# A change to a kernel

A Trainium2 kernel in raw Bass. Each change is traced through the code before it is run; then its result is given, and at the end why.

## The inputs

From the reference program:

~~~python
D_MODEL = 1024
BATCH = 1
SEQ = 256
DEPTH = 2
GRID_W = 64
CTX_LEN = 256
HEADS_A = 4
HD_A = 64
VD_A = 2 * HD_A
WIDTH_A = HEADS_A * VD_A
HEADS_B = 4
KV_HEADS_B = 2
REP_B = HEADS_B // KV_HEADS_B
HD_B = 64
WIDTH_B = HEADS_B * HD_B
WINDOW = 128
BLOCK = 128
CONV_CH = 256
CONV_K = 31
MIX_WIDTH = WIDTH_A + WIDTH_B + CONV_CH
SEG_QA = HEADS_A * 2 * HD_A
SEG_KA = HEADS_A * 2 * HD_A
SEG_VA = HEADS_A * VD_A
SEG_QB = HEADS_B * HD_B
SEG_KB = KV_HEADS_B * HD_B
SEG_VB = KV_HEADS_B * HD_B
SEG_UC = 2 * CONV_CH
IN_WIDTH = SEG_QA + SEG_KA + SEG_VA + SEG_QB + SEG_KB + SEG_VB + SEG_UC
SPLIT_POINTS = (SEG_QA,
                SEG_QA + SEG_KA,
                SEG_QA + SEG_KA + SEG_VA,
                SEG_QA + SEG_KA + SEG_VA + SEG_QB,
                SEG_QA + SEG_KA + SEG_VA + SEG_QB + SEG_KB,
                SEG_QA + SEG_KA + SEG_VA + SEG_QB + SEG_KB + SEG_VB)
N_EXPERTS = 16
N_GROUPS = 4
EXPERTS_PER_GROUP = N_EXPERTS // N_GROUPS
TOP_K = 2
def setup_inputs(seed: int = 0) -> dict:
    key = jax.random.key(seed)
    ks = jax.random.split(key, 24)
    D = D_MODEL
    def nrm(k, shape, s):
        return jax.random.normal(k, shape, jnp.float32) * s
    return {
        'x': nrm(ks[0], (BATCH, SEQ, D), 1.0),
        'c': nrm(ks[1], (BATCH, D), 1.0),
        'ctx': nrm(ks[2], (BATCH, CTX_LEN, D), 1.0),
        'c_ctx': nrm(ks[3], (D,), 1.0),
        'w_ada': nrm(ks[4], (DEPTH, D, 6 * D), 0.5 * D ** -0.5),
        'b_ada': nrm(ks[5], (DEPTH, 6 * D), 0.02),
        'g_mix': 1.0 + nrm(ks[6], (DEPTH, D), 0.05),
        'w_in': nrm(ks[7], (DEPTH, D, IN_WIDTH), D ** -0.5),
        'diff_lambda': nrm(ks[8], (DEPTH, 4, HD_A), 0.1),
        'diff_norm_g': 1.0 + nrm(ks[9], (DEPTH, VD_A), 0.05),
        'attn_sink': nrm(ks[10], (DEPTH, HEADS_B), 0.5),
        'conv_w': nrm(ks[11], (DEPTH, CONV_K, CONV_CH), CONV_K ** -0.5),
        'conv_b': nrm(ks[12], (DEPTH, CONV_CH), 0.02),
        'conv_ln_g': 1.0 + nrm(ks[13], (DEPTH, CONV_CH), 0.05),
        'conv_ln_b': nrm(ks[14], (DEPTH, CONV_CH), 0.02),
        'w_out': nrm(ks[15], (DEPTH, MIX_WIDTH, D), MIX_WIDTH ** -0.5),
        'g_ffn': 1.0 + nrm(ks[16], (DEPTH, D), 0.05),
        'router_w': nrm(ks[17], (D, N_EXPERTS), D ** -0.5),
        'router_bias': nrm(ks[18], (N_EXPERTS,), 0.01),
        'w1': nrm(ks[19], (DEPTH, N_EXPERTS, D, EXPERT_FF), D ** -0.5),
        'w3': nrm(ks[20], (DEPTH, N_EXPERTS, D, EXPERT_FF), D ** -0.5),
        'w2': nrm(ks[21], (DEPTH, N_EXPERTS, EXPERT_FF, D), EXPERT_FF ** -0.5),
        'g_final': 1.0 + nrm(ks[22], (D,), 0.05),
    }
def setup_inputs(seed=0):
    import zlib
    import numpy as np
    out = dict(_drawn_inputs(seed))
    spreads = {}
    factors = {'diff_lambda': 2.881,
     'attn_sink': 25.563,
     'conv_b': 6.345,
     'conv_ln_g': 3.389,
     'conv_ln_b': 8.0,
     'diff_norm_g': 3.422}
    for name, (base, spread) in spreads.items():
        noise = np.random.default_rng([zlib.crc32(name.encode()), seed]).standard_normal(out[name].shape)
        drawn = base * np.exp(spread * noise) if base else spread * noise
        out[name] = jnp.asarray(drawn.astype(out[name].dtype))
    for name, factor in factors.items():
        out[name] = (out[name] * factor).astype(out[name].dtype)
    return out
~~~

## The kernel

This version passes the check below. Parts that the changes do not touch are left out, as marked.

~~~python
import itertools
import math
from contextlib import ExitStack
import concourse.bass as bass
import numpy as np
from concourse import mybir
P = 128
D = 1024
KD = D // P
S_LAT = 256
S_CTX = 256
TOK = S_LAT + S_CTX
TILES = TOK // P
DEPTH = 2
GRID_W = 64
HD = 64
BLK_A, BLK_B = 4, 2
# ... lines 18 to 22 left out
E_N, E_G, E_F = 16, 4, 512
SLOT = 32
SLOT_BITS = SLOT.bit_length() - 1
NG = P // SLOT
NW = D // NG
NCH = NW // P
BMAX = 2 * TOK // SLOT + E_N
# ... lines 30 to 34 left out
NO_ROW = 1 << 20
# ... lines 36 to 39 left out
RING = 6
GROUPS = 3
EXTRA = 3 * GROUPS - RING
# ... lines 43 to 47 left out
C_I4 = C_I16 + 16
C_TOK = C_I4 + 4
# ... lines 50 to 56 left out
C_W = C_SINK + DEPTH * 4
def routed(l):
    return TOK if l < DEPTH - 1 else S_LAT
# ... lines 60 to 113 left out
        nq = TILES if l == 0 else 2
# ... lines 115 to 208 left out
    last = {j[0]: j for j in in_jobs(l)}
# ... lines 210 to 229 left out
    nq = units[-1][0] + 1
# ... lines 231 to 267 left out
    nq = TILES if l == 0 else 2
# ... lines 269 to 272 left out
def hybrid_moe_kernel(nc, A):
    fp32, i32 = mybir.dt.float32, mybir.dt.int32
    ALU, ACT, AX = mybir.AluOpType, mybir.ActivationFunctionType, mybir.AxisListType
    PLAN, USES = bank_plan()
    ctx = ExitStack()
    with ctx:
        def sb(name, shape, dt=fp32):
            return ctx.enter_context(nc.sbuf_tensor(name, shape, dt))
        def sem(name):
            return ctx.enter_context(nc.semaphore(name))
        def sems(name, n):
            return [sem(f"{name}_{k}") for k in range(n)]
        ring = sb("ring", [P, RING, KD, CHUNK])
        HT = sb("HT", [P, KD, TOK])
        XG = sb("XG", [P, TILES + 2, D])
        X = XG[:, 0:TILES]
        gate = XG[:, TILES:TILES + 2]
        cst = sb("cst", [P, C_W])
# ... lines 291 to 300 left out
        AB = sb("AB", [P, DEPTH, 2, 2, KD])
        FA = sb("FA", [P, 2, 2, KD])
# ... lines 303 to 317 left out
        AW = 2560 + 2 * 3072 + 1024 + 1144 + 1024 + 3840
        area = sb("area", [P, AW])
        at = [0]
        def cut(width, start=None):
            if start is not None:
                at[0] = start
            piece = area[:, at[0]:at[0] + width]
            at[0] += width
            assert at[0] <= AW, at[0]
            return piece
# ... lines 328 to 337 left out
        WM = [piece[:, 0:KD * 2 * E_N].rearrange("p (k c e) -> p k c e", k=KD, c=2) for piece in (area[:, at[0]:at[0] + KD * 2 * E_N], acc[:, 0])]
        O = [cut(BLK * P), area[:, ZP_AT:ZP_AT + BLK * P]]
# ... lines 340 to 342 left out
        def mst_of(key):
            l_, q = key
            if l_ == 0:
                return gate[:, 0 if q == 0 else 1, 0:CHUNK]
            return bias12[:, 1] if key == LATE else acc[:, 0 if q == 0 else 1, 0:CHUNK]
        YS = cut(TILES * D, 0).rearrange("p (t d) -> p t d", t=TILES)
# ... lines 349 to 355 left out
        rows_in = area[:, ROWS_AT:at[0]]
# ... lines 357 to 359 left out
        hn = cut(2 * D, 0).rearrange("p (b d) -> p b d", b=2)
        H2 = cut(TILES * D, 3 * D).rearrange("p (t d) -> p t d", t=TILES)
        at[0] += 2 * D
# ... lines 363 to 372 left out
        m2 = cut(2 * 16).rearrange("p (t g b) -> p t g b", g=E_G, b=2)
        s2 = cut(2 * 16).rearrange("p (t g b) -> p t g b", g=E_G, b=2)
        grp, geq, gcd, gone, v4, s4, rank4 = (cut(16).rearrange("p (t g) -> p t g", g=E_G) for _ in range(7))
        is4 = cut(2 * 16).rearrange("p (k t g) -> p k t g", k=2, g=E_G)
        pv, pe_, gt, eq = (cut(RW).rearrange("p (t a b) -> p t a b", a=4, b=4) for _ in range(4))
        gm, cm = (cut(TILES) for _ in range(2))
        w2k = cut(2 * TILES).rearrange("p (k t) -> p k t", k=2)
        wsum = cut(TILES)
        rkf = cut(2 * TILES).rearrange("p (k t) -> p k t", k=2)
        rki = cut(2 * TILES).bitcast(i32).rearrange("p (k t) -> p k t", k=2)
        ji = cut(2 * TILES).bitcast(i32).rearrange("p (k t) -> p k t", k=2)
        pi = cut(2 * TILES).bitcast(i32).rearrange("p (k t) -> p k t", k=2)
# ... lines 385 to 391 stand in the diff
        gidx = [cut(1).bitcast(i32) for _ in range(2)]
        sidx = [cut(1).bitcast(i32) for _ in range(2)]
        xg = cut(2 * NW)
        xs = cut(NW)
        YM_AT = at[0]
        xT = cut(NW, 0).rearrange("p (a s) -> p a s", a=NCH)
        sg = cut(NW)
        gg = cut(NW)
        gT = cut(NCH * 64).rearrange("p (c s) -> p c s", c=NCH)
        ym = cut(2 * NW)
        EX_AT = max(at[0], 2816)
        PO = cut(2 * TILES * P, 0).rearrange("p (a s) -> p a s", s=P)
        CO = cut(2 * TILES * CB).rearrange("p (a c) -> p a c", c=CB)
        RH = cut(2 * TILES * 2 * CB).rearrange("p (a w c) -> p a w c", w=2, c=CB)
        assert at[0] <= EX_AT
        UNIT = KD * CHUNK
# ... lines 408 to 415 stand in the diff
        modD = nc.dram_tensor("mod_rows", [DEPTH, 2, 6 * D], fp32).ap()
        h2D = [nc.dram_tensor(f"h2_rows_{l}", [routed(l), D], fp32).ap() for l in range(DEPTH)]
        yD = [nc.dram_tensor(f"expert_rows_{l}", [2 * routed(l), D], fp32).ap() for l in range(DEPTH)]
        full = sems("bank_full", 8)
        evict = sems("bank_evicted", 8)
        ring_full = sems("ring_full", RING + EXTRA)
        ring_free = sems("ring_free", RING + EXTRA)
# ... lines 423 to 431 left out
        phase = sem("phase")
        c_in = sem("c_in")
        bias_in = sems("bias_in", 3)
# ... lines 435 to 442 left out
        u_done = sems("logits_scaled", DEPTH)
        sig_done = sems("logit_exps", DEPTH)
# ... lines 445 to 453 left out
        nm_done = sems("negmax", DEPTH)
        pr_done = sems("probs", DEPTH)
        o_ss = sems("head_squares", DEPTH)
        o_rs = sems("head_rstd", DEPTH)
        o_done = sems("heads_normed", DEPTH)
        gate_in = sems("gate_in", DEPTH)
        gate2_in = sem("ffn_gate_in")
        bc_in = sems("ffn_rows_in", DEPTH)
        bc_done = sems("ffn_scale_made", DEPTH)
        x_add = sems("residual_added", DEPTH)
        ss2 = sems("squares2", DEPTH)
        rs2 = sems("rstd2", DEPTH)
        h2_done = sems("h2_made", DEPTH)
        h2_out = sems("h2_stored", DEPTH)
        m_done = sem("choices_made")
        pl_done = sem("slots_made")
        oh_done = sems("slot_choices_made", DEPTH)
        nb_ready = sem("counts_ready")
        gath = [sems(f"tokens_gathered_{l}", 2) for l in range(DEPTH)]
        xs_rdy = sems("tokens_copied", DEPTH)
        xt_full = sems("xT_product", DEPTH)
        xt_rdy = sems("xT_copied", DEPTH)
        gt_full = sems("gT_product", DEPTH)
        gt_rdy = sems("gT_copied", DEPTH)
        w13_full = sems("w13_product", DEPTH)
        si_rdy = sems("silu_made", DEPTH)
        g_rdy = sems("hidden_made", DEPTH)
        w2_full = sems("w2_product", DEPTH)
        y_rdy = sems("y_copied", DEPTH)
        spare_in = sem("spare_half_in")
# ... lines 484 to 489 stand in the diff
        sidx_set = sems("scatter_rows_set", DEPTH)
        sp_passed = sem("sp_waits_passed")
        pe_passed = sem("pe_waits_passed")
        pool_passed = sem("pool_waits_passed")
        fin_g = sem("final_gain_in")
        fin_o = sem("final_made")
        stored = sem("output_stored")
        def bank(key):
            return ps[:, PLAN[key][0], :]
# ... lines 499 to 512 left out
        def barrier(e, n):
            e.drain().then_inc(phase, 1)
            e.wait_ge(phase, 4 * n)
        def hold(e, semaphore, value, passed):
            e.wait_ge(semaphore, value)
            e.sem_inc(passed, 1)
        def bar(l, k):
            return 2 * l + {2: 1, 5: 2, 6: 3}[k]
        ident = cst[:, C_ID:C_ID + P]
        tri = cst[:, C_TRI:C_TRI + P]
        ones = cst[:, C_ONE:C_ONE + P]
# ... lines 524 to 528 left out
        extra = [HT[:].rearrange("p k t -> p (k t)"), area[:, U7_AT:U7_AT + UNIT]]
        def unit_of_slot(x):
            return ring[:, x] if x < RING else extra[x - RING].rearrange("p (k n) -> p k n", k=KD)
        def is_spare(l, e, turn, w):
            return isinstance(turn, int) and (e, w) == (GROUPS, 0)
        def spare_of(l):
            if l == DEPTH - 1:
                return [XG[:, 2:TILES + 2].rearrange("p t d -> p (t d)").rearrange("p (k n) -> p k n", k=KD)]
            return [piece.rearrange("p (k n) -> p k n", k=KD // 2) for piece in (gate.rearrange("p c d -> p (c d)"), area[:, AW - UNIT // 2:AW])]
# ... lines 538 to 553 left out
        def expert_uses(l, e, x, turn=0):
            return EXPERTS[l][1][x] + e // GROUPS + turn
        def pieces(x):
            return 2 if x == RING + EXTRA - 1 else 1
        def landed(l, e, x, turn=0):
            return 16 * pieces(x) * (expert_uses(l, e, x, turn) + 1)
        def ffn_gain(l):
            return acc.rearrange("p c t -> p (c t)") if l == 0 else gate[:, 1]
        def ffn_rows(l, cnd):
            if l:
                return X[:, 2:4]
            rows = ring[:, EXPERTS[l][0][1][0]].rearrange("p k n -> p (k n)")
            return rows[:, cnd * 2 * D:(cnd + 1) * 2 * D].rearrange("p (v d) -> p v d", v=2)
        w_ada_v = A["w_ada"].rearrange("l (k p) n -> l p k n", p=P)
        w_in_v = A["w_in"].rearrange("l (k p) n -> l p k n", p=P)
        w_out_v = A["w_out"].rearrange("l (k p) n -> l p k n", p=P)
        w13_v = [A[w].rearrange("l e (p k) n -> l e p k n", p=P) for w in ("w1", "w3")]
        w2_v = A["w2"].rearrange("l e (a p k) n -> l e p a k n", p=P, a=2)
        block = ctx.enter_context(nc.Block())
        @block.sync
        def _(sp):
            def load(l, n, src):
                if use(l, n):
                    sp.wait_ge(ring_free[slot(l, n)], use(l, n))
                dst = unit_of_ada(slot(l, n)) if n[0] == "ada" else ring[:, slot(l, n)]
                sp.dma_start(dst, src).then_inc(ring_full[slot(l, n)], 16)
            sp.dma_start(X[:, 0:2], A["x"].rearrange("b (t p) d -> p (b t) d", p=P)).then_inc(x_in, 16)
            sp.dma_start(X[:, 2:4], A["ctx"].rearrange("b (t p) d -> p (b t) d", p=P)).then_inc(x_in, 16)
            for l in range(DEPTH):
                for name in front_units(l):
                    if l and name == ("uc",):
                        sp.wait_ge(y_in[1], 16 * l)
# ... lines 586 to 593 left out
                    if l == 0 and name == ("uc",):
                        sp.dma_start(rows_in[:, late_rows], A["rows"][:, late_rows]).then_inc(par2_in, 16)
                        sp.dma_start(cst[:, late_cst], A["cst"][:, late_cst]).then_inc(cst2_in, 16)
                def load_expert(e, turn, at_e, which=(0, 1, 2)):
                    peeled, last = isinstance(turn, int), l == DEPTH - 1
                    for w in which:
                        x = expert_slots(l, e)[w]
                        if peeled and e == 1 and w == 0 and l == 0:
# ... lines 602 to 607 stand in the diff
                            sp.wait_ge(gath[l][0], 16)
                        n = expert_uses(l, e, x, turn)
                        if not (peeled and e < 2):
                            ey, wy = (e - 1, w + 1) if w < 2 else (e, 0)
                            if peeled:
                                two_ahead = ({(2, 1): (2, 0), (2, 2): (3, 0), (3, 0): (1, 2), (3, 1): (2, 1), (3, 2): (2, 2)},
# ... lines 614 to 616 left out
                            hold(sp, ring_full[y], landed(l, ey, y, turn), sp_passed)
                        if is_spare(l, e, turn, w):
                            sp.wait_ge(h2_done[l] if last else x_add[l], routed(l) // P)
                        elif not isinstance(n, int) or n > 0:
                            hold(sp, ring_free[x], n, sp_passed)
                        src = w13_v[w][l, bass.ds(at_e, 1)].squeeze(0) if w < 2 else w2_v[l, bass.ds(at_e, 1)].squeeze(0)
                        if is_spare(l, e, turn, w) and not last:
                            for a, signal in enumerate((spare_in, ring_full[x])):
                                sp.dma_start(spare_of(l)[a], src[:, KD // 2 * a:KD // 2 * (a + 1)]).then_inc(signal, 16)
                        elif w < 2:
                            sp.dma_start(spare_of(l)[0] if is_spare(l, e, turn, w) else unit_of_slot(x), src).then_inc(ring_full[x], 16)
                        elif pieces(x) == 1:
                            sp.dma_start(w2_of_slot(x), src).then_inc(ring_full[x], 16)
                        else:
                            for a in range(2):
                                sp.dma_start(w2_of_slot(x)[:, a], src[:, a]).then_inc(ring_full[x], 16)
# ... lines 633 to 638 left out
                    load_expert(3, 0, 3, (1, 2))
                else:
                    load_expert(2, 0, 2, (0, 1))
                    load_expert(3, 0, 3, (0,))
                    load_expert(2, 0, 2, (2,))
                    load_expert(3, 0, 3, (1, 2))
# ... lines 645 to 651 stand in the diff
            g = nc.gpsimd
            chain = [0]
            def link(ins):
                chain[0] += 1
                ins.then_inc(pool_chain, 1)
                pool.wait_ge(pool_chain, chain[0])
# ... lines 658 to 663 left out
            def pass_barrier(n):
                pool.sem_inc(phase, 1)
                pool.wait_ge(phase, 4 * n)
            def load_bias(n):
                l_, q = MODS[n]
                for j in range(4):
                    col = (4 * q + j) * CHUNK
                    pool.dma_start(bias_of(n)[32 * j:32 * j + 32, :],
                                   A["b_ada"][l_:l_ + 1, col:col + CHUNK].broadcast_to([32, CHUNK])).then_inc(bias_in[n % 3], 16)
            def store_mod(n):
                l_, q = MODS[n]
                for j in range(4):
                    col = (4 * q + j) * CHUNK
                    pool.dma_start(modD[l_, :, col:col + CHUNK], mst_of(MODS[n])[32 * j:32 * j + 2, :]).then_inc(mod_out[MODS[n]], 16)
            def load_ffn_rows(l):
                if l == 0:
                    x = EXPERTS[l][0][1][0]
                    pool.wait_ge(ring_free[x], EXPERTS[l][1][x])
                for cnd in range(2 if l == 0 else 1):
                    for v in range(2):
                        pool.dma_start(ffn_rows(l, cnd)[:, v], modD[l, cnd:cnd + 1, (3 + v) * D:(4 + v) * D].broadcast_to([P, D])).then_inc(bc_in[l], 16)
                pool.dma_start(ffn_gain(l), A["g_ffn"][l:l + 1, :].broadcast_to([P, D])).then_inc(bc_in[l], 16)
            for l in range(DEPTH):
# ... lines 687 to 690 left out
                if l == 0:
                    for i in range(TILES):
                        pool.wait_ge(ss_done, i + 1)
                        rsqrt(rstd[:, i:i + 1], ss[:, i:i + 1], ms[:, i:i + 1], D).then_inc(rs_done, 1)
                g.memset(zpad[:, :, :, 0:PADC], 0.0)
                g.memset(zpad[:, :, :, PADC + S_LAT:], 0.0).then_inc(pads, 1)
# ... lines 697 to 707 left out
                pass_barrier(bar(l, 2))
# ... lines 709 to 712 left out
                for cnd in range(conds):
                    pool.dma_start(gate[:, cnd], modD[l, cnd:cnd + 1, 2 * D:3 * D].broadcast_to([P, D])).then_inc(gate_in[l], 16)
# ... lines 715 to 726 left out
                for i in range(nq):
                    pool.wait_ge(ss2[l], i + 1)
                    rsqrt(rstd[:, i:i + 1], ss[:, i:i + 1], ms[:, i:i + 1], D).then_inc(rs2[l], 1)
# ... lines 730 to 732 left out
                h2_rows = h2D[l].rearrange("t (q n) -> (t q) n", q=NG)
                y_rows = yD[l].rearrange("t (q n) -> (t q) n", q=NG)
                def gather(n, r, made_=0):
                    if not isinstance(n, int) or n >= 2:
                        hold(pool, xs_rdy[l], n - 1, pool_passed)
# ... lines 738 to 740 left out
                    else:
                        g.tensor_copy(at_, TG[:, bass.ds(n, 1)]).then_inc(gidx_set[l], 1)
                        hold(pool, gidx_set[l], made_ + 1, pool_passed)
                    pool.indirect_dma_start(xg[:, r * NW:(r + 1) * NW], None, h2_rows, bass.IndirectOffsetOnAxis(ap=at_, axis=0),
                                            bounds_check=routed(l) * NG - 1, oob_is_err=False).then_inc(gath[l][r], 16)
                def scatter(m, r):
                    if not isinstance(m, int):
                        hold(pool, scat[l][r], pool.snap(sent) * 8, pool_passed)
                    g.tensor_copy(sidx[r], TS[:, bass.ds(m, 1)]).then_inc(sidx_set[l], 1)
                    hold(pool, sidx_set[l], m + 1, pool_passed)
                    hold(pool, y_rdy[l], m + 2, pool_passed)
                    pool.indirect_dma_start(y_rows, bass.IndirectOffsetOnAxis(ap=sidx[r], axis=0), ym[:, r * NW:(r + 1) * NW], None,
                                            bounds_check=2 * routed(l) * NG - 1, oob_is_err=False).then_inc(scat[l][r], 16)
                for n in range(PEEL):
                    gather(n, n % 2)
                pairs = pool.value_load(nb[0:1, E_N + 1:E_N + 2], min_val=PEEL, max_val=BMAX // 2 + 2)
# ... lines 757 to 764 left out
                        scatter(pool.snap(sent) + r, r)
                    pool.reg_add(sent, sent, 2)
                for r in range(2):
                    scatter(pool.snap(sent) + r, r)
                for r in range(2):
                    hold(pool, scat[l][r], pool.snap(sent) * 8 + 16, pool_passed)
# ... lines 771 to 778 stand in the diff
                if l == DEPTH - 1:
                    barrier(pool, bar(l, 6))
        @block.scalar
        def _(act):
            s = nc.scalar
            act.dma_start(CR[0:8, :], A["c"].rearrange("b (r n) -> (b r) n", n=P)).then_inc(c_in, 16)
            act.dma_start(CR[8:16, :], A["c_ctx"].rearrange("(r n) -> r n", n=P)).then_inc(c_in, 16)
            act.dma_start(ident, A["cst"][:, C_ID:C_ID + P]).then_inc(cst_in, 16)
            act.dma_start(PR, A["rows"][:, 0:P]).then_inc(par_in, 16)
            act.wait_ge(c_in, 32)
            s.activation(CRS[0:16, :], CR[0:16, :], ACT.Silu).then_inc(c_silu, 1)
            def third(l, i):
                act.wait_ge(comb[l], i + 1)
                s.activation(SQ[:, i], X[:, i], ACT.Square, accum_out=ss[:, i:i + 1]).then_inc(ss_done, 1)
            for l in range(DEPTH):
                nq = TILES if l == 0 else 2
                n_ln = TOK if l == 0 else S_LAT
                if l == 0:
                    act.wait_ge(x_in, 32)
                    for t in range(TILES):
                        s.activation(YS[:, t], X[:, t], ACT.Square, accum_out=ss[:, t:t + 1]).then_inc(ss_done, 1)
                def modulated(q):
                    key = ("nT", l, q)
                    wait_made(act, key)
                    cnd, kk = q // 4, 2 * (q % 4)
                    for a in range(2):
                        last = s.activation(HT[:, kk + a, cnd * 256:cnd * 256 + 256], bank(key)[:, a * 256:a * 256 + 256], ACT.Identity,
                                            bias=AB[:, l, cnd, 0, kk + a:kk + a + 1], scale=AB[:, l, cnd, 1, kk + a:kk + a + 1])
# ... lines 807 to 877 left out
                barrier(act, bar(l, 2))
# ... lines 879 to 916 left out
                def second(i):
                    act.wait_ge(x_add[l], i + 1)
                    s.activation(H2[:, i], X[:, i], ACT.Square, accum_out=ss[:, i:i + 1]).then_inc(ss2[l], 1)
# ... lines 920 to 944 left out
                    if st_[0] == "T":
                        columns(st_[1])
                        if st_[1] < nq - 1:
                            store_h2(st_[1])
                act.wait_ge(u_done[l], 1)
                s.activation(e_t[:, 0:nq], e_b[:, 0:nq], ACT.Exp, scale=-1.0).then_inc(sig_done[l], 1)
# ... lines 951 to 963 stand in the diff
                    for i in range(2):
                        act.wait_ge(fin_o, i + 1)
                        act.dma_start(A["out"].rearrange("b (t p) d -> p (b t) d", p=P)[:, i], X[:, i]).then_inc(stored, 16)
                    act.wait_ge(stored, 32)
                    barrier(act, bar(l, 6))
        @block.vector
        def _(dve):
# ... lines 971 to 981 left out
            def late_parameters():
# ... lines 983 to 990 left out
                v.tensor_reduce(lamx[:], DLP, AX.X, ALU.add).then_inc(lam_sum, 1)
                dve.wait_ge(lam_exp, 1)
                for l in range(DEPTH):
                    v.scalar_tensor_tensor(neglam[:, l:l + 1], lamx[:, l, 1:2], -lambda_init(l), lamx[:, l, 0:1], ALU.add, ALU.subtract)
# ... lines 995 to 1002 left out
            def mod_columns(l):
# ... lines 1004 to 1006 left out
                for cnd in range(2):
                    dst = [AB[:, l, cnd, w].rearrange("p (j b) -> p b j", b=4) for w in range(2)]
                    v.tensor_copy(dst[0], cols[:, :, 0:2, cnd])
                    last = v.scalar_tensor_tensor(dst[1], cols[:, :, 2:4, cnd], 1.0, PC[:, l, 0:8].rearrange("p (j b) -> p b j", b=4), ALU.add, ALU.mult)
                taken(last, key)
                dve.drain().then_inc(ab_done, 1)
            def ffn_columns(l, q):
# ... lines 1014 to 1016 left out
                for cnd in range(2):
                    dst = FA[:, q - 1, cnd].rearrange("p (j b) -> p b j", b=4)
                    if q == 1:
                        last = v.tensor_copy(dst, cols[:, :, 2:4, cnd])
                    else:
# ... lines 1022 to 1036 stand in the diff
                    v.tensor_tensor(WM[l][:, :, cnd], rw, FA[:, 0, cnd].unsqueeze(2).to_broadcast([P, KD, E_N]), ALU.mult)
                dve.drain().then_inc(rm_done, 1)
            def logit_bias(l):
                wait_made(dve, ("lb", l))
                taken(v.tensor_copy(LB[:].rearrange("p c e -> p (c e)"), bank(("lb", l))[:, 0:2 * E_N]), ("lb", l))
            for l in range(DEPTH):
                nq = TILES if l == 0 else 2
                conds = nq // 2
                n_ln = TOK if l == 0 else S_LAT
                n_seq = conds
                def normed(t):
                    dve.wait_ge(rs_done, TILES * l + t + 1)
                    v.tensor_scalar(YS[:, t], X[:, t], rstd[:, t:t + 1], None, ALU.mult).then_inc(y_done, 1)
# ... lines 1050 to 1060 left out
                for q in (0, 2) if l else range(4):
                    key = ("nT", l, q)
                    wait_made(dve, key)
                    cnd, kk = q // 4, 2 * (q % 4)
                    for a in range(2):
                        last = v.tensor_scalar(HT[:, kk + a, cnd * 256:cnd * 256 + 256], bank(key)[:, a * 256:a * 256 + 256],
                                               AB[:, l, cnd, 1, kk + a:kk + a + 1], AB[:, l, cnd, 0, kk + a:kk + a + 1], ALU.mult, ALU.add)
# ... lines 1068 to 1075 left out
                def conv_taps():
                    for k in range(KCONV):
                        for c2 in range(2):
                            src = zpad[:, c2, 0:n_seq, k:k + S_LAT]
                            dst = acc[:, c2, 0:n_ln].rearrange("p (s t) -> p s t", s=n_seq)
                            w = CW[:, c2, l * KCONV + k:l * KCONV + k + 1]
                            if k == 0:
                                v.tensor_scalar(dst, src, w, PC[:, l, 9 + c2:10 + c2], ALU.mult, ALU.add)
# ... lines 1084 to 1192 left out
                barrier(dve, bar(l, 2))
# ... lines 1194 to 1223 left out
                def take_o(k):
# ... lines 1225 to 1232 left out
                    if u == BLK - 1 and m == 1:
# ... lines 1234 to 1236 left out
                        v.tensor_reduce(ss4[:, i % 2], G[:, 0].rearrange("p (h d) -> p h d", h=4), AX.X, ALU.add).then_inc(o_ss[l], 1)
# ... lines 1238 to 1241 left out
                def add_half(i, h):
                    cnd = i // 2
# ... lines 1244 to 1289 left out
                def make_h2(i):
                    cnd = i // 2
# ... lines 1292 to 1295 left out
                    v.tensor_tensor(rows, hn[:, i % 2].rearrange("t (p k) -> t p k", k=KD), ffn_rows(l, cnd)[:, 0].rearrange("t (p k) -> t p k", k=KD), ALU.add).then_inc(h2_done[l], 1)
# ... lines 1297 to 1313 left out
                def T3(x_):
                    return x_[:, 0:nq]
                def over(x_, n):
                    return x_[:, 0:nq].unsqueeze(2).to_broadcast([P, nq, n])
                def consts(c0, n):
                    return cst[:, c0:c0 + n].unsqueeze(1).to_broadcast([P, nq, n])
# ... lines 1320 to 1322 left out
                v.reciprocal(T3(e_s), T3(e_s))
                dve.drain()
                v.tensor_tensor(T3(e_b), T3(e_s), rb.unsqueeze(1).to_broadcast([P, nq, E_N]), ALU.add)
                dve.drain()
                four = T3(e_b).rearrange("p t (g e) -> p t g e", e=4)
                v.tensor_tensor(T3(m2), four[:, :, :, 0::2], four[:, :, :, 1::2], ALU.max)
                v.tensor_tensor(T3(s2), four[:, :, :, 0::2], four[:, :, :, 1::2], ALU.add)
                dve.drain()
                v.tensor_tensor(T3(grp), T3(m2)[:, :, :, 0], T3(m2)[:, :, :, 1], ALU.add)
                v.tensor_tensor(T3(geq), T3(s2)[:, :, :, 0], T3(s2)[:, :, :, 1], ALU.max)
                dve.drain()
                v.tensor_tensor(T3(grp), T3(grp), T3(geq), ALU.max)
                dve.drain()
                v.tensor_reduce(gm[:, 0:nq], T3(grp), AX.X, ALU.max)
                dve.drain()
                v.tensor_tensor(T3(geq), T3(grp), over(gm, E_G), ALU.is_ge)
                dve.drain()
                v.scalar_tensor_tensor(T3(gcd), T3(geq), -float(E_G), consts(C_I4, E_G), ALU.mult, ALU.add)
                dve.drain()
                v.tensor_reduce(cm[:, 0:nq], T3(gcd), AX.X, ALU.min)
                dve.drain()
                v.tensor_tensor(T3(gone), T3(gcd), over(cm, E_G), ALU.is_equal)
                dve.drain()
                def by_group(x_):
                    return T3(x_).rearrange("p t (g e) -> p t e g", e=4)
                def along(x_, axis):
                    return T3(x_).unsqueeze(axis).to_broadcast([P, nq, 4, 4])
                lt4 = cst[:, C_LT:C_LT + 16].rearrange("p (a b) -> p a b", a=4).unsqueeze(1).to_broadcast([P, nq, 4, 4])
                v.tensor_tensor(T3(pv), by_group(e_b), along(gone, 2), ALU.mult)
                v.tensor_tensor(T3(pe_), by_group(e_s), along(gone, 2), ALU.mult)
                dve.drain()
                v.tensor_reduce(T3(v4), T3(pv), AX.X, ALU.add)
                dve.drain()
                v.tensor_tensor(T3(eq), along(v4, 2), along(v4, 3), ALU.is_equal)
                v.tensor_tensor(T3(gt), along(v4, 2), along(v4, 3), ALU.is_gt)
                dve.drain()
                v.tensor_tensor(T3(eq), T3(eq), lt4, ALU.mult)
                dve.drain()
                v.tensor_tensor(T3(gt), T3(gt), T3(eq), ALU.add)
                dve.drain()
                v.tensor_reduce(T3(rank4), T3(gt), AX.X, ALU.add)
                dve.drain()
                for k in range(2):
                    v.tensor_scalar(is4[:, k, 0:nq], T3(rank4), float(k), None, ALU.is_equal)
                dve.drain()
                for k in range(2):
                    v.tensor_tensor(T3(oh[k]).rearrange("p t (g e) -> p t g e", e=4), along(gone, 3), is4[:, k, 0:nq].unsqueeze(2).to_broadcast([P, nq, 4, 4]), ALU.mult)
# ... lines 1370 to 1384 stand in the diff
                v.tensor_reduce(w2k[:, :, 0:nq], is4[:, :, 0:nq], AX.X, ALU.add)
                dve.drain()
                v.tensor_tensor(wsum[:, 0:nq], w2k[:, 0, 0:nq], w2k[:, 1, 0:nq], ALU.add)
                dve.drain()
                v.reciprocal(wsum[:, 0:nq], wsum[:, 0:nq])
                dve.drain()
                for k in range(2):
                    v.tensor_tensor(PAY[:, k, 0:nq, 1], w2k[:, k, 0:nq], wsum[:, 0:nq], ALU.mult)
                key = ("rk", l)
                wait_made(dve, key)
                v.tensor_scalar(nbi[:], bank(key)[:, TILES * E_N:(TILES + 1) * E_N], float(SLOT - 1), float(SLOT), ALU.add, ALU.max)
                dve.drain()
                v.tensor_scalar(nb[:, 0:E_N], nbi[:], SLOT_BITS, None, ALU.arith_shift_right)
                dve.drain()
                v.tensor_tensor_scan(off[:, 1:E_N + 1], nb[:, 0:E_N], cst[:, C_LT + 16:C_LT + 16 + E_N], 0.0, ALU.add, ALU.add)
                dve.drain()
                v.tensor_copy(nb[:, E_N:E_N + 1], off[:, E_N:E_N + 1])
                taken(v.scalar_tensor_tensor(T3(e_t), off[:, 0:E_N].unsqueeze(1).to_broadcast([P, nq, E_N]), float(SLOT),
# ... lines 1403 to 1405 left out
                for k in range(2):
                    v.tensor_tensor(e_2[:, k, 0:nq], T3(e_t), T3(oh[k]), ALU.mult)
                dve.drain()
                v.tensor_scalar(nb[:, E_N + 1:E_N + 2], nbi[:, 0:1], 1, None, ALU.arith_shift_right)
                v.tensor_reduce(rkf[:, :, 0:nq], e_2[:, :, 0:nq], AX.X, ALU.add)
# ... lines 1411 to 1414 left out
                v.tensor_scalar(pi[:, :, 0:nq], rki[:, :, 0:nq], SLOT - 1, None, ALU.bitwise_and)
                dve.drain()
                for k in range(2):
                    v.tensor_tensor(CO[:, k * nq:(k + 1) * nq], ji[:, k, 0:nq].unsqueeze(2).to_broadcast([P, nq, CB]), consts(C_COL, CB), ALU.is_equal)
                dve.drain()
                for k in range(2):
                    v.tensor_tensor(PO[:, k * nq:(k + 1) * nq], pi[:, k, 0:nq].unsqueeze(2).to_broadcast([P, nq, P]), consts(C_SLOT, P), ALU.is_equal)
                    for w in range(2):
# ... lines 1423 to 1428 stand in the diff
                taken(v.tensor_copy(TW[:], bank(key)[:, CB:2 * CB]), key)
                dve.drain()
                v.tensor_scalar(TG[:], TS[:], NG * NO_ROW + NG * routed(l) - 1, None, ALU.bitwise_and)
                dve.drain().then_inc(pl_done, 1)
                dve.drain().then_inc(nb_ready, 1)
                dve.sem_inc(y_rdy[l], 1)
                blocks = dve.value_load(nb[0:1, E_N:E_N + 1], min_val=E_N, max_val=BMAX)
                def copy_xT(b):
                    hold(dve, xt_full[l], b + 1, dve_passed)
                    v.tensor_copy(xT.rearrange("p a s -> p (a s)"), ps[:, B_XT, 0:NW]).then_inc(xt_rdy[l], 1)
                def copy_x(n):
                    if isinstance(n, int):
                        dve.wait_ge(gath[l][n % 2], 16 * (n // 2) + 16)
                        at_ = n % 2 * NW
                    else:
                        hold(dve, gath[l][0], 16 * ((n + 2) // 2), dve_passed)
                        hold(dve, gath[l][1], 16 * ((n + 1) // 2), dve_passed)
                        at_ = n % 2 * NW
                    v.tensor_copy(xs, xg[:, bass.ds(at_, NW)]).then_inc(xs_rdy[l], 1)
                def copy_y(m):
                    hold(dve, w2_full[l], m + 1, dve_passed)
                    if isinstance(m, int):
                        if m >= 2:
                            dve.wait_ge(scat[l][m % 2], 16 * (m // 2))
# ... lines 1453 to 1459 stand in the diff
                    v.scalar_tensor_tensor(gg[0:64, :].rearrange("s (c p) -> s p c", c=NCH), sg[0:64, :].rearrange("s (p c) -> s p c", c=NCH),
                                           TW[0:64, bass.ds(b, 1)], ps[64:P, B_W13, 0:NW].rearrange("s (p c) -> s p c", c=NCH),
                                           ALU.mult, ALU.mult).then_inc(g_rdy[l], 1)
                    if not isinstance(b, int) or b:
                        copy_y(b - 1)
# ... lines 1465 to 1470 stand in the diff
                for b in range(PEEL):
                    step(b)
                copied = dve.alloc_register(f"dve_blocks_{l}")
                dve.reg_mov(copied, PEEL - 1)
                with dve.Fori(PEEL, blocks) as b:
                    step(b)
# ... lines 1477 to 1483 stand in the diff
                    dve.wait_ge(fin_g, 16)
                    for i in range(2):
                        dve.wait_ge(rs_done, TILES * DEPTH + i + 1)
                        v.scalar_tensor_tensor(X[:, i], X[:, i], rstd[:, i:i + 1], GFIN, ALU.mult, ALU.mult).then_inc(fin_o, 1)
                if l == DEPTH - 1:
                    barrier(dve, bar(l, 6))
        @block.tensor
        def _(pe):
# ... lines 1492 to 1528 left out
            def ada_part(l, q, k):
# ... lines 1530 to 1538 left out
                if k == KD - 1:
                    made(last, key)
                    pe.drain().then_inc(ring_free[x], 1)
                elif k % 2:
                    last.then_inc(ring_free[x], 1)
# ... lines 1544 to 1546 left out
            for l in range(DEPTH):
# ... lines 1548 to 1552 left out
                def columns_of(q):
# ... lines 1554 to 1557 left out
                    cnd, kk = q // 4, 2 * (q % 4)
# ... lines 1559 to 1590 left out
                for x_, job in enumerate(jobs):
# ... lines 1592 to 1617 left out
                    if x_ == len(jobs) - 1 or jobs[x_ + 1][0] != seg:
                        pe.drain().then_inc(ring_free[slot(l, (seg,))], 1)
# ... lines 1620 to 1642 left out
                barrier(pe, bar(l, 2))
# ... lines 1644 to 1654 left out
                for st_ in attention_steps(l):
# ... lines 1656 to 1690 left out
                    elif what == "O":
# ... lines 1692 to 1696 left out
                        c0, w = (u * P, P) if u < BLK_A else (512 + (u - BLK_A) * HD, HD)
# ... lines 1698 to 1726 left out
                for st_ in route_steps(l):
                    if st_[0] == "W":
                        for k in range(KD):
                            out_part(*st_[1:], k)
                        pe.drain().then_inc(ring_free[slot(l, ("out", st_[2]))], 1)
# ... lines 1732 to 1758 left out
                def gT_product(b, free=()):
                    hold(pe, g_rdy[l], b, pe_passed)
                    for c in range(NCH):
                        last = t_.transpose(ps[:, B_GT, c * 64:(c + 1) * 64], gg[0:64, c * P:(c + 1) * P], ident[0:64, 0:64])
                        if c < min(len(free), NCH - 1):
                            last.then_inc(ring_free[free[c]], 1)
                    last.then_inc(gt_full[l], 1)
                    for x in free[NCH - 1:]:
                        pe.drain().then_inc(ring_free[x], 1)
                def w2_product(b, sl, until=None):
                    pe.wait_ge(gt_rdy[l], b)
                    pe.wait_ge(y_rdy[l], b)
# ... lines 1771 to 1778 left out
                def step(slots, prev_slot, waits, free=(), first=False, up=None, release=None):
# ... lines 1780 to 1788 left out
                    for k in range(KD):
                        lhsT = xT[:, k % NCH, k // NCH * SLOT:(k // NCH + 1) * SLOT]
                        for j in range(NG):
# ... lines 1792 to 1794 left out
                            if k * NG + j < len(free):
                                last.then_inc(ring_free[free[k * NG + j]], 1)
                    last.then_inc(w13_full[l], 1)
                    token_columns(b + 1)
                    if not first:
                        w2_product(b, prev_slot, waits[2] if waits else None)
                        if release is not None:
                            pe.drain().then_inc(ring_free[release], 1)
# ... lines 1803 to 1837 left out
                pe.drain().then_inc(ring_free[sl[2]], 1)
                barrier(pe, bar(l, 5))
                if l == DEPTH - 1:
                    barrier(pe, bar(l, 6))
_NAMES = ["x", "c", "ctx", "c_ctx", "w_ada", "b_ada", "w_in", "w_out", "g_ffn", "w1", "w3", "w2", "g_final"]
def kernel(**inputs):
# ... lines 1844 to 1846 left out
    arrays, A = {}, {}
    for name in _NAMES:
        a = np.ascontiguousarray(inputs[name])
        arrays[f"in_{name}"] = a
        A[name] = nc.dram_tensor(f"in_{name}", a.shape, mybir.dt.from_np(a.dtype), kind="ExternalInput").ap()
    arrays["in_cst"] = constants(inputs)
    arrays["in_rows"] = parameter_rows(inputs)
    A["rows"] = nc.dram_tensor("in_rows", arrays["in_rows"].shape, mybir.dt.float32, kind="ExternalInput").ap()
    A["cst"] = nc.dram_tensor("in_cst", arrays["in_cst"].shape, mybir.dt.float32, kind="ExternalInput").ap()
    A["out"] = nc.dram_tensor("out", (1, S_LAT, D), mybir.dt.float32, kind="ExternalOutput").ap()
    hybrid_moe_kernel(nc, A)
    return run_bass_kernel_spmd(nc, [arrays], core_ids=[0]).results[0]["out"]
~~~

## The check

Each version is built for the chip and then run in the instruction-level simulator with its race detector on. The run must end, and the outputs must be finite and agree with the reference within bounds. A version can fail by a data race, a semaphore race, a deadlock, NaN or inf, wrong values, a read of memory that it has not written, or a refusal by the build. The simulator fills memory that was never written with NaN and refuses most reads of bytes that still belong to an earlier tile. The race detector takes semaphore waits and drains, with what follows from them, as order. Queue order serves between TensorE's matmuls and transposes, except in the row-tile case below; on another engine it does not order a compute instruction's write after an earlier compute instruction's read, whatever the distance. It also counts as data races, when nothing orders them, two engines on one PSUM bank and 32-partition quadrant, reads included; two matmuls from different row tiles of one tiling mode into one bank and quadrant; and two Pool instructions in which different Q7 cores both read or both write the same 16 partitions, the cores being counted from each operand's start partition. A wait on an engine's compute instruction covers its earlier compute instructions. Most reads of SBUF or PSUM bytes last written under another tensor's name are refused, padding included.

## Change 1, to the kernel above

~~~diff
--- before.py
+++ after.py
@@ -385,7 +385,9 @@
         PAY = cut(2 * TILES * 2).rearrange("p (k t w) -> p k t w", k=2, w=2)
         off = cut(E_N + 1)
         nbi = cut(E_N).bitcast(i32)
-        nb = cut(E_N + 2).bitcast(i32)
+        nb = cut(E_N + 4).bitcast(i32)
+        order = cut(16).rearrange("p (t g) -> p t g", g=E_G)
+        swap = cut(TILES)
         TG = cut(CB).bitcast(i32)
         TS = cut(CB).bitcast(i32)
         TW = cut(CB)
@@ -408,8 +410,10 @@
         U7_AT = HTR_AT - UNIT
         piece_step = HTR_AT - EX_AT
         assert EX_AT + UNIT // 2 <= U7_AT and HTR_AT + UNIT // 2 <= R_AT and EX_AT + 2 * piece_step <= AW
-        Y = cut(2 * TILES * D, 0).rearrange("p (t k d) -> p t k d", t=TILES, k=2)
-        GFIN = cut(D)
+        YB = cut(TILES * D, 0).rearrange("p (t d) -> p t d", t=TILES)
+        YA = cut(TILES * D, U7_AT).rearrange("p (t d) -> p t d", t=TILES)
+        GFIN = area[:, U7_AT + 2 * D:U7_AT + 3 * D]
+        G4 = area[:, AW - NW:AW]
         SQ = cut(TILES * D).rearrange("p (t d) -> p t d", t=TILES)
         ps = ctx.enter_context(nc.psum_tensor("ps", [P, 8, CHUNK], fp32))
         B_XT, B_GT, B_W13, B_W2 = 0, 1, 2, 3
@@ -484,6 +488,8 @@
         scat = [sems(f"y_scattered_{l}", 2) for l in range(DEPTH)]
         dve_passed = sem("dve_waits_passed")
         y_in = sems("y_in", TILES)
+        ya_in = sems("first_choice_y_in", TILES)
+        act_passed = sem("act_waits_passed")
         comb = sems("y_added", DEPTH)
         pool_chain = sem("pool_chain")
         gidx_set = sems("gather_rows_set", DEPTH)
@@ -602,6 +608,10 @@
                             sp.wait_ge(h2_done[l], routed(l) // P)
                         if peeled and e == 2 and w == 0:
                             sp.wait_ge(x_add[l], routed(l) // P)
+                            if last:
+                                for j in range(NG):
+                                    c0 = 5 * D + j * NW
+                                    sp.dma_start(G4[SLOT * j:SLOT * (j + 1)], modD[l, 0:1, c0:c0 + NW].broadcast_to([SLOT, NW])).then_inc(gate2_in, 16)
                         if peeled and e == 2 and w == (2 if last else 1):
                             sp.wait_ge(pl_done, l + 1)
                             sp.wait_ge(h2_out[l], 16 * (routed(l) // P))
@@ -645,7 +655,7 @@
                 with sp.Fori(1, (E_N - 1) // GROUPS) as i:
                     for q in range(GROUPS):
                         load_expert(1 + q, i, 3 * i + 1 + q)
-                for cnd in range(routed(l) // S_LAT):
+                for cnd in range(2 if l == 0 else 0):
                     sp.dma_start(gate[:, cnd], modD[l, cnd:cnd + 1, 5 * D:6 * D].broadcast_to([P, D])).then_inc(gate2_in, 16)
         @block.gpsimd
         def _(pool):
@@ -771,8 +781,6 @@
                 pass_barrier(bar(l, 5))
                 if l + 1 == LATE[0]:
                     load_bias(MODS.index(LATE))
-                if l == DEPTH - 1:
-                    pool.dma_start(GFIN, A["g_final"].rearrange("(a n) -> a n", a=1).broadcast_to([P, D])).then_inc(fin_g, 16)
                 for i in range(nq):
                     pool.wait_ge(ss_done, TILES * (l + 1) + i + 1)
                     rsqrt(rstd[:, i:i + 1], ss[:, i:i + 1], ms[:, i:i + 1], D).then_inc(rs_done, 1)
@@ -951,13 +959,22 @@
                 store_h2(nq - 1)
                 act.wait_ge(nb_ready, l + 1)
                 blocks = act.value_load(nb[0:1, E_N:E_N + 1], min_val=E_N, max_val=BMAX)
+                even = act.value_load(nb[0:1, E_N + 2:E_N + 3], min_val=16 * (E_N // 2), max_val=16 * BMAX)
+                odd = act.value_load(nb[0:1, E_N + 3:E_N + 4], min_val=16 * (E_N // 2 - 1), max_val=16 * BMAX)
                 with act.Fori(0, blocks) as b:
                     act.wait_ge(w13_full[l], b + 1)
                     s.activation(sg[0:64, :], ps[0:64, B_W13, 0:NW], ACT.Silu).then_inc(si_rdy[l], 1)
+                y_v = yD[l].rearrange("(k t p) d -> p t k d", k=2, p=P)
+                hold(act, scat[l][0], even, act_passed)
+                hold(act, scat[l][1], odd, act_passed)
+                act.wait_ge(ring_free[RING + 1], expert_uses(l, E_N - 2, RING + 1) + 1)
+                for i in range(nq):
+                    act.dma_start(YA[:, i], y_v[:, i, 0]).then_inc(ya_in[i], 16)
+                if l == DEPTH - 1:
+                    act.dma_start(GFIN, A["g_final"].rearrange("(a n) -> a n", a=1).broadcast_to([P, D])).then_inc(fin_g, 16)
                 barrier(act, bar(l, 5))
-                y_v = yD[l].rearrange("(k t p) d -> p t k d", k=2, p=P)
                 for i in range(nq):
-                    act.dma_start(Y[:, i], y_v[:, i]).then_inc(y_in[i], 16)
+                    act.dma_start(YB[:, i], y_v[:, i, 1]).then_inc(y_in[i], 16)
                 for i in range(nq if l else nq - 1):
                     third(l, i)
                 if l == DEPTH - 1:
@@ -1022,15 +1039,20 @@
                         last = v.scalar_tensor_tensor(dst, cols[:, :, 0:2, cnd], 1.0, PC[:, l, 15:23].rearrange("p (j b) -> p b j", b=4), ALU.add, ALU.mult)
                 taken(last, key)
                 dve.drain().then_inc(fc_done, 1)
+            def combine_first(l, i):
+                if i == 0 and l == 0:
+                    dve.wait_ge(gate2_in, 32)
+                dve.wait_ge(ya_in[i], 16 * (l + 1))
+                if l == 0:
+                    v.tensor_tensor(YA[:, i], YA[:, i], gate[:, i // 2], ALU.mult)
+                    dve.drain()
+                v.tensor_tensor(X[:, i], X[:, i], YA[:, i], ALU.add)
             def combine(l, i):
-                if i == 0:
-                    dve.wait_ge(gate2_in, 16 * (2 * l + (routed(l) // S_LAT)))
                 dve.wait_ge(y_in[i], 16 * (l + 1))
-                v.tensor_tensor(Y[:, i, 0], Y[:, i, 0], Y[:, i, 1], ALU.add)
-                dve.drain()
-                v.tensor_tensor(Y[:, i, 0], Y[:, i, 0], gate[:, i // 2], ALU.mult)
-                dve.drain()
-                v.tensor_tensor(X[:, i], X[:, i], Y[:, i, 0], ALU.add).then_inc(comb[l], 1)
+                if l == 0:
+                    v.tensor_tensor(YB[:, i], YB[:, i], gate[:, i // 2], ALU.mult)
+                    dve.drain()
+                v.tensor_tensor(X[:, i], X[:, i], YB[:, i], ALU.add).then_inc(comb[l], 1)
             def router_rows(l):
                 for cnd in range(2):
                     v.tensor_tensor(RM[:, cnd], rw, FA[:, 1, cnd].unsqueeze(2).to_broadcast([P, KD, E_N]), ALU.mult)
@@ -1370,15 +1392,21 @@
                 dve.drain()
                 v.tensor_tensor(T3(MM), T3(oh[0]), T3(oh[1]), ALU.add).then_inc(m_done, 1)
                 v.memset(PM[:, 0], 0.0)
+                v.tensor_tensor(T3(order), is4[:, 0, 0:nq], is4[:, 1, 0:nq], ALU.subtract)
                 for i in range(nq):
                     dve.drain()
+                    if i == 0:
+                        v.tensor_tensor(T3(order), T3(order), consts(C_I4, E_G), ALU.mult)
+                    if i == 1:
+                        v.tensor_reduce(swap[:, 0:nq], T3(order), AX.X, ALU.add)
                     last = v.tensor_tensor(PM[:, i + 1], PM[:, i], MM[:, i], ALU.add)
                 last.then_inc(m_done, 1)
                 v.memset(off[:, 0:1], 0.0)
                 v.tensor_reduce(T3(s4), T3(pe_), AX.X, ALU.add)
-                for k in range(2):
-                    v.tensor_scalar(PAY[:, k, 0:nq, 0], cst[:, C_TOK:C_TOK + nq], float(k * routed(l) - NO_ROW), None, ALU.add)
-                dve.drain()
+                v.tensor_scalar(swap[:, 0:nq], swap[:, 0:nq], 0.0, float(routed(l)), ALU.is_gt, ALU.mult)
+                dve.drain()
+                v.scalar_tensor_tensor(PAY[:, 0, 0:nq, 0], cst[:, C_TOK:C_TOK + nq], float(-NO_ROW), swap[:, 0:nq], ALU.add, ALU.add)
+                v.scalar_tensor_tensor(PAY[:, 1, 0:nq, 0], cst[:, C_TOK:C_TOK + nq], float(routed(l) - NO_ROW), swap[:, 0:nq], ALU.add, ALU.subtract)
                 for k in range(2):
                     v.tensor_tensor(is4[:, k, 0:nq], is4[:, k, 0:nq], T3(s4), ALU.mult)
                 dve.drain()
@@ -1423,6 +1451,10 @@
                         last = v.tensor_tensor(RH[:, k * nq:(k + 1) * nq, w], CO[:, k * nq:(k + 1) * nq],
                                                PAY[:, k, 0:nq, w].unsqueeze(2).to_broadcast([P, nq, CB]), ALU.mult)
                     last.then_inc(oh_done[l], 1)
+                v.tensor_scalar(nb[:, E_N + 3:E_N + 4], nb[:, E_N + 1:E_N + 2], 16.0, -32.0, ALU.mult, ALU.add)
+                v.tensor_tensor(nb[:, E_N + 2:E_N + 3], nb[:, E_N:E_N + 1], nb[:, E_N + 1:E_N + 2], ALU.subtract)
+                dve.drain()
+                v.tensor_scalar(nb[:, E_N + 2:E_N + 3], nb[:, E_N + 2:E_N + 3], 16.0, 16.0, ALU.mult, ALU.add)
                 key = ("tb", l)
                 wait_made(dve, key)
                 v.tensor_scalar(TS[:], bank(key)[:, 0:CB], float(NG), cst[:, C_Q:C_Q + 1], ALU.mult, ALU.add)
@@ -1453,7 +1485,11 @@
                     else:
                         hold(dve, scat[l][0], 16 * (m // 2), dve_passed)
                         hold(dve, scat[l][1], 16 * ((m - 1) // 2), dve_passed)
-                    v.tensor_copy(ym[:, bass.ds(m % 2 * NW, NW)], ps[:, B_W2, 0:NW]).then_inc(y_rdy[l], 1)
+                    dst = ym[:, bass.ds(m % 2 * NW, NW)]
+                    if l == 0:
+                        v.tensor_copy(dst, ps[:, B_W2, 0:NW]).then_inc(y_rdy[l], 1)
+                    else:
+                        v.tensor_tensor(dst, ps[:, B_W2, 0:NW], G4, ALU.mult).then_inc(y_rdy[l], 1)
                 def step(b):
                     copy_xT(b + 1)
                     hold(dve, si_rdy[l], b + 1, dve_passed)
@@ -1465,6 +1501,8 @@
                     hold(dve, gt_full[l], b + 1, dve_passed)
                     v.tensor_copy(gT.rearrange("p c s -> p (c s)"), ps[:, B_GT, 0:NCH * 64]).then_inc(gt_rdy[l], 1)
                     copy_x(b + 2)
+                if l:
+                    dve.wait_ge(gate2_in, 32 + 16 * NG)
                 copy_x(0)
                 copy_xT(0)
                 copy_x(1)
@@ -1477,7 +1515,11 @@
                     dve.reg_add(copied, copied, 1)
                 copy_y(dve.snap(copied))
                 dve.drain().then_inc(y_rdy[l], 1)
-                barrier(dve, bar(l, 5))
+                dve.drain().then_inc(phase, 1)
+                for i in range(nq):
+                    combine_first(l, i)
+                dve.drain()
+                dve.wait_ge(phase, 4 * bar(l, 5))
                 for i in range(nq if l else 2):
                     combine(l, i)
                 if l == DEPTH - 1:
~~~

### Trace

1. The hunks, in order.
 - `nb` grows to 18 words; `order` [P,TILES,4] and `swap` [P,TILES] are new.
 - `Y` becomes `YB` at 0 and `YA` at `U7_AT`; `GFIN` and `G4` move; `SQ` now follows `YA`.
 - Semaphores `ya_in` and `act_passed` are new.
 - SP loads `G4` in the last layer (4 DMAs on `gate2_in`); the layer-1 gate load is dropped.
 - Pool loses the `GFIN` load.
 - ACT reads `even` and `odd`, waits on `scat`, and loads `YA` before barrier 5 and `YB` after it.
 - DVE splits `combine`, computes `swap`, changes `PAY`, fills `nb[E_N+2..3]`, scales by `G4` in `copy_y`, and waits on `gate2_in`.
 - DVE raises `phase` itself, then runs `combine_first`.

2. Space. `nb` grows by 2 words, and `order` and `swap` add 16 and 4. `YA` is 4*1024 = 4096 words from `U7_AT`, and `UNIT` is 8*CHUNK; with `CHUNK` 512 (a bank width) it is exactly `extra[1]`. In layer 1 only tiles 0 and 1 of `YA` are used, so `GFIN` at `U7_AT + 2*D` lies beyond them. `YB` ends at 4096. The assert gives `U7_AT` >= 2816+2048 = 4864, so `YB` and `YA` are disjoint. `cut` asserts that `SQ` fits.

3. Does `YA` land on a weight slot still in use? `act.wait_ge(ring_free[RING + 1], expert_uses(l, E_N - 2, RING + 1) + 1)` waits for the release after expert 14's use. The slot tables are left out, so whether expert 15 uses this slot is not visible; nothing printed contradicts it.

4. The payload. `order` is (is4[0]-is4[1]) times `C_I4`, and its sum is the index difference of the two chosen experts in the group. `swap` is `routed(l)` if that difference is positive. `PAY[0]` = tok-NO_ROW+swap and `PAY[1]` = tok+routed-NO_ROW-swap. So half 0 of `yD` holds the lower-indexed expert. The magnitudes stay below 2^24. The mask for `TG` strips multiples of `routed`, so gathers are unchanged.

5. The waits on `scat`. Pair count: DVE's `copy_x(b + 2)` consumes up to block blocks+1, so blocks+2 gathers are needed and pairs = (blocks+3)>>1; the line setting `nbi[0]` is left out.
 - blocks = 16: pairs 9, odd = 144-32 = 112, even = 16*7+16 = 128. Even scatters 0..14 are 8 (128); odd ones 1..13 are 7 (112). Block 15 is not waited for.
 - blocks = 17: pairs 10, odd 128, even 128. Block 16 is not waited for.
 - blocks = 48: pairs 25, odd 368, even 384. Block 47 is not waited for.
 Both minima equal the `value_load` bounds. Every expert has at least one block (`ALU.max` with SLOT), so the last block is expert 15's. It is never the lower of two, so it writes half 1 only. By real addresses the `YA` read is disjoint from that scatter. Whether the detector resolves an indirect destination to rows or to all of `y_rows` is not shown.

6. Could these waits hang? `scat` reaches these values without ACT's help after its last Silu. `combine_first` waits for `ya_in`, and in layer 0 `gate2_in` 32, which SP raises outside the barrier. No cycle appears. DVE's wait `32 + 16*NG` = 96 matches 2*16 + 4*16; SP issues those before its `pl_done` wait.

7. `combine_first` after the early `phase` increment: DVE reads `YA` and writes `X` while others may pass barrier 5 only once all four increments exist. After it ACT writes `YB` (disjoint from `YA`), and `third` writes `SQ` after `comb`. The `dve.drain()` orders X's first add before the second. That closes.

8. `copy_y` with `G4`: `tensor_tensor` with one PSUM input and one SBUF input is legal. `nb[E_N+2]` is subtracted, drained, scaled, and drained again by the `pl_done` drain. Closed.

9. Same-engine order around `swap`. The drains come from the loop `for i in range(nq): dve.drain()`.
 - Layer 0, nq = 4: i=0 drain, `order` multiply; i=1 drain, `tensor_reduce(swap)`; i=2 and i=3 each drain. The later `v.tensor_scalar(swap...)` is ordered.
 - Layer 1, nq = 2: i=0 drain, multiply; i=1 drain, `tensor_reduce(swap)`, PM add; the loop ends. Then `v.memset(off[:, 0:1], 0.0)`, `v.tensor_reduce(T3(s4), ...)`, and `v.tensor_scalar(swap[:, 0:nq], swap[:, 0:nq], 0.0, ...)`.
 Does any drain or wait stand between the reduce and the in-place read and write? `last.then_inc(m_done, 1)` only increments; DVE waits for nothing. The first drain comes after the `tensor_scalar`. So the read of `swap`, and its overwrite, follow the reduce with three instructions between them and no drain.

10. Does queue order close it? The Trainium skill's Vector engine page says the automatic DRAIN does not make a same-engine read-after-write safe, though it reports one intervening op removing the staleness in its measurement. So the value in hardware is likely right. The check, however, takes waits and drains as order, and between compute instructions grants queue order only to TensorE's matmuls and transposes, except in the row-tile case. The surrounding routing code drains between every dependent pair printed. Distance is therefore not an order there.

11. Weighing. The certain gap is `swap` in layer 1: a write and a dependent access with nothing between that the detector takes as order, on every schedule. A second candidate of the same class is the `YA` load beside the last scatter, if destinations are judged whole; in layer 0 that would be met first. Values, hangs and space look sound. The forecast is a data race; the remaining doubt is whether the detector excuses a read-after-write three instructions apart.

Verdict before the run: it fails with a data race (chance of passing: 27 in 100).

### Result

The version failed with a data race.

~~~text
RaceCondition: Single-core race (core 0)
READ(area) without proper synchronization with prior op WRITE(area) which is DVE instruction #875, but this READ is only synchronized with DVE instructions through #874.
Prior Instruction I-3271 : DVE TensorReduce out=[dt.float32@area_set+12457:[[15736, 128], [1, 2]]] in=[dt.float32@area_set+12441:[[15736, 128], [4, 2], [1, 4]]] op=AluOpType.add axis=AxisListType.X 
Current Instruction I-3275 : DVE TensorScalarPtr out=[dt.float32@area_set+12457:[[15736, 128], [1, 2]]] in=[dt.float32@area_set+12457:[[15736, 128], [1, 2]], 0, 256] op0=AluOpType.is_gt reverse0=False op1=AluOpType.mult reverse1=False apply_transpose=False is_tensor_scalar_addr=False is_scalar_tensor_tensor=False is_tensor_tensor_scan=False negate_second_output=False 
~~~

## Trying a fix

Step 9 found it: I-3271 is layer 1's `tensor_reduce` into `swap` (width 2, offset 12457), and I-3275 is the `is_gt`, `mult` `tensor_scalar` with 256. DVE #875 is the unordered prior write. A drain before the reader is missing, since the loop ends at `i == 1`.

~~~diff
--- before.py
+++ after.py
@@ -1404,4 +1404,5 @@
                 v.memset(off[:, 0:1], 0.0)
                 v.tensor_reduce(T3(s4), T3(pe_), AX.X, ALU.add)
+                dve.drain()
                 v.tensor_scalar(swap[:, 0:nq], swap[:, 0:nq], 0.0, float(routed(l)), ALU.is_gt, ALU.mult)
                 dve.drain()
~~~

The new drain orders the reduce before both the read and the overwrite of `swap` in either layer. It changes no semaphore count and no space. The chains through `order`, `nb`, `PAY` and `YA` already have drains between dependent instructions. What remains is later layer 1 work that the first fault may have hidden: the `G4` load, the `YA` and `GFIN` loads into a weight slot, and the wait that frees it. That risk is moderate. Chance of passing: 77 in 100.

The patched version passed the check.

The run confirms that the drain orders the layer 1 reduce before the in-place use of `swap`, and that nothing later in the check fails; the patched version was not run on a chip. The patch cures the fault for the check with real order. It keeps the whole change and gives up only the freedom to overlap across one more drain. No other printed place needs the same mend.

## Why change 1 failed

The deciding rule is the check's: drains and waits order two dependent DVE instructions, and DVE queue order does not. Before the change, `PAY` was made from constants, and a drain stood between the `s4` reduce and its reader, so nothing here needed another.

A chip is likely unharmed: the Trainium skill's Vector engine page measured that one intervening DVE op removes stale reads, and three intervene.

On a chip. Only the checker objects to this; by the code and the pages no harm to the result on a chip follows (not run).

The trace in hindsight. The forecast was right, by the true cause. Step 9 decided it, and the message and the passing run agree with it. Step 1 misstates two details that do not bear on the verdict: `nb` grows from `E_N + 2` = 18 words to `E_N + 4` = 20, not to 18, and `G4` does not move, since the diff adds it and removes no earlier one.

Step 5's pair formula and step 3's slot use rested on left-out lines. The values of step 5 recount: 112 and 128, 128 and 128, 368 and 384 for `odd` and `even` at 16, 17 and 48 blocks.

Step 11's second candidate, the `YA` load beside the last scatter, also stands in the patched version, which the check accepts. So the simulator does not object there; that settles nothing about the chip. The doubt whether the detector excuses a dependence three instructions apart is settled: it does not.

To carry over. When a change threads new DVE steps through the drains of an existing loop, run the loop at its smallest trip count and check that a drain, or a wait that covers the writer, still follows the last new write before its first reader or overwriter, since the check gives DVE queue order alone no credit.
